# A change to a kernel

A Trainium2 kernel in Tile. Each change is traced through the code before it is run; then its result is given, and at the end why.

## The inputs

From the reference program:

~~~python
D_MODEL = 1024
BATCH = 1
SEQ = 512
DEPTH = 1
ATTN_GROUPS = ((128, 1), (512, 4), (2048, 16))
N_ATTN_GROUPS = len(ATTN_GROUPS)
HEADS_PER_GROUP = 6
ATTN_HEADS = N_ATTN_GROUPS * HEADS_PER_GROUP
HEAD_DIM = 64
ATTN_WIDTH = ATTN_HEADS * HEAD_DIM
ATTN_OUT_WIDTH = HEADS_PER_GROUP * HEAD_DIM
REL_BUCKETS = 32
REL_MAX_DISTANCE = 2048
POOL_WINDOWS = (2, 4, 8, 16)
POOL_WIDTH = D_MODEL
POOL_GROUP = POOL_WIDTH // len(POOL_WINDOWS)
SSD_INNER = D_MODEL
SSD_HEAD_DIM = 64
SSD_HEADS = SSD_INNER // SSD_HEAD_DIM
SSD_GROUPS = 2
SSD_STATE = 128
SSD_CONV = 4
SSD_CHUNK = 128
SSD_XBC = SSD_INNER + 2 * SSD_GROUPS * SSD_STATE
D_FF = 2816
FFN_CONV = 3
N_BRANCH = 3
NORM_EPS = 1e-6
IN_SPLIT_SIZES = (ATTN_WIDTH, ATTN_WIDTH, ATTN_WIDTH, POOL_WIDTH, SSD_INNER, SSD_XBC, SSD_HEADS, N_BRANCH * D_MODEL)
IN_WIDTH = sum(IN_SPLIT_SIZES)
kernel_name = "hybrid_gated_dilattn_pool_ssd_trunk"
~~~

The reference program's inputs, by name, type and shape:

~~~text
x: float32 [1, 512, 1024]
rel_bias: float32 [32, 18]
ln1_g: float32 [1, 1024]
w_in: float32 [1, 1024, 10128]
b_gate: float32 [1, 3072]
w_a: float32 [1, 384, 1024]
pool_w: float32 [1, 4, 256, 256]
pool_scale: float32 [1, 1024]
w_b: float32 [1, 1024, 1024]
ssd_conv_w: float32 [1, 4, 1536]
ssd_conv_b: float32 [1, 1536]
ssd_dt_bias: float32 [1, 16]
ssd_a_log: float32 [1, 16]
ssd_d: float32 [1, 16]
ssd_norm_w: float32 [1, 1024]
w_c: float32 [1, 1024, 1024]
w_o: float32 [1, 1024, 1024]
ln2_g: float32 [1, 1024]
ffn_w_up: float32 [1, 1024, 5632]
ffn_conv_w: float32 [1, 3, 5632]
ffn_conv_b: float32 [1, 5632]
ffn_w_down: float32 [1, 2816, 1024]
final_g: float32 [1024]
~~~

## The kernel

This version passes the check below.

~~~python
import math
from contextlib import ExitStack
import numpy as np
import concourse.bass as bass
import concourse.tile as tile
from concourse import mybir
from concourse._compat import with_exitstack
F32 = mybir.dt.float32
F32R = mybir.dt.float32r
AF = mybir.ActivationFunctionType
OP = mybir.AluOpType
AX = mybir.AxisListType
P = 128
S = 512
D = 1024
KD = D // P
EPS = 1e-6
HEADS = 6
DH = 64
AW = 1152
GROUPS = ((128, 1), (512, 4), (2048, 16))
BUCKETS = 32
MAXDIST = 2048
NEG = -1e30
SH = 16
DFF = 2816
KF = DFF // P
C_Q, C_K, C_V = 0, AW, 2 * AW
C_POOL = 3 * AW
C_Z = C_POOL + D
C_XBC = C_Z + D
C_DT = C_XBC + 1536
C_GATE = C_DT + SH
R_OFF = (0, 384, 640)
R_LEN = (384, 256, 256)
R_ALL = 896
STEPS = (1, 1, 4)
def _bucket(dist):
    half = BUCKETS // 2
    if dist < half:
        return dist
    large = half + int(math.log(dist / half) / math.log(MAXDIST / half) * (BUCKETS - half))
    return min(large, BUCKETS - 1)
def _constants():
    eye = np.eye(P, dtype=np.float32)
    tri = np.triu(np.ones((P, P), np.float32))
    hot = np.zeros((BUCKETS + 1, R_ALL), np.float32)
    for (window, dil), off, n, zero, step in zip(GROUPS, R_OFF, R_LEN, (255, 127, 127), STEPS):
        for j in range(n):
            rel = (zero - j) // step
            if (zero - j) % step == 0 and 0 <= rel <= window // dil:
                hot[_bucket(rel * dil), off + j] = 1.0
            else:
                hot[BUCKETS, off + j] = NEG
    ramp = np.ones((4, 16), np.float32)
    for g in range(4):
        w = 2 << g
        for t in range(w):
            ramp[g, t] = w / (t + 1.0)
    return {"c_eye": eye, "c_tri": tri, "c_hot": hot, "c_ramp": ramp}
class Job:
    def __init__(self, parts, k, c, body):
        self.parts, self.k, self.c, self.body = parts, k, c, body
        self.raw = self.split = None
        self.late = self.short = False
@with_exitstack
def trunk(ctx: ExitStack, tc, out, x, rel_bias, ln1_g, w_in, b_gate, w_a, pool_w, pool_scale, w_b,
          ssd_conv_w, ssd_conv_b, ssd_dt_bias, ssd_a_log, ssd_d, ssd_norm_w, w_c, w_o, ln2_g,
          ffn_w_up, ffn_conv_w, ffn_conv_b, ffn_w_down, final_g, c_eye, c_tri, c_hot, c_ramp):
    nc = tc.nc
    act, dve, pool, pe, sp = nc.scalar, nc.vector, nc.gpsimd, nc.tensor, nc.sync
    x, w_in, w_a, w_b, w_c, w_o = x[0], w_in[0], w_a[0], w_b[0], w_c[0], w_o[0]
    w_up, w_down = ffn_w_up[0], ffn_w_down[0]
    out = out[0]
    cpool = ctx.enter_context(tc.tile_pool(name="const", bufs=1))
    rows = ctx.enter_context(tc.tile_pool(name="rows", bufs=1))
    wraw = ctx.enter_context(tc.tile_pool(name="wraw", bufs=2))
    wspl = ctx.enter_context(tc.tile_pool(name="wspl", bufs=2))
    upool = ctx.enter_context(tc.tile_pool(name="upool", bufs=1))
    big = ctx.enter_context(tc.tile_pool(name="big", bufs=NBIG))
    alp = ctx.enter_context(tc.tile_pool(name="alp", bufs=6))
    ypool = ctx.enter_context(tc.tile_pool(name="ypool", bufs=2))
    tiny = ctx.enter_context(tc.tile_pool(name="tiny", bufs=8))
    psum = ctx.enter_context(tc.tile_pool(name="psum", bufs=4, space=bass.MemoryType.PSUM))
    dram = ctx.enter_context(tc.tile_pool(name="dram", bufs=1, space=bass.MemoryType.DRAM))
    if ORDERED:
        ctx.enter_context(tc.manual_schedule(engines=ORDERED))
    def T(name, dt=F32, shape=(P, S)):
        return big.tile(list(shape), dt, name=name, tag="t")
    def A(name):
        return alp.tile([P, S], F32, name=name, tag="al")
    def MM(name):
        return psum.tile([P, S], F32, name=name, tag="mm")
    def SM(name):
        return psum.tile([P, S], F32, name=name, tag="sm")
    def small(name, shape, dt=F32):
        return tiny.tile(list(shape), dt, name=name, tag="tiny")
    eye = cpool.tile([P, P], F32, name="eye")
    tri = cpool.tile([P, P], F32, name="tri")
    ones = cpool.tile([P, P], F32, name="ones")
    waiting, running = [], []
    second = []
    def flush():
        while second:
            second.pop(0)()
    def step():
        flush()
        for it in list(running):
            try:
                next(it)
            except StopIteration:
                running.remove(it)
        if waiting:
            it = waiting.pop(0)
            running.append(it)
            try:
                next(it)
            except StopIteration:
                running.remove(it)
    def after(n, it):
        for _ in range(n):
            yield
        yield from it
    def finish():
        while waiting or running:
            step()
    def fetch(job, cuts=1):
        raw = job.raw = wraw.tile([P, job.k, job.c], F32, name="raw", tag="raw")
        at = 0
        for src in job.parts:
            n = src.shape[-1] // cuts
            for i in range(cuts):
                sp.dma_start(raw[:, :, at:at + n], src[:, :, i * n:(i + 1) * n])
                at += n
    def split(job, cuts=1, later=False, eng=None, halves=False):
        k, c = job.k, job.c
        h = wspl.tile([P, k, c], F32R, name="wh", tag="wh")
        l = wspl.tile([P, k, c], F32R, name="wl", tag="wl")
        w = c // cuts
        job.split = h, l
        def high(i):
            o = slice(i * w, (i + 1) * w)
            act.copy(h[:, :, o], job.raw[:, :, o])
        def low(i):
            o = slice(i * w, (i + 1) * w)
            (eng or dve).tensor_tensor(l[:, :, o], job.raw[:, :, o], h[:, :, o].bitcast(F32),
                                       OP.subtract)
        def lows():
            for i in range(cuts):
                low(i)
                yield
        if halves:
            high(0)
            low(0)
            second.append(lambda: (high(1), low(1)))
            return
        for i in range(cuts):
            high(i)
        if later:
            return lows()
        for _ in lows():
            pass
    def wsrc(w, k0, k1, c0, c1):
        return w[k0 * P:k1 * P, c0:c1].rearrange("(k p) c -> p k c", p=P)
    def mm3(ps, wh, wl, xh, xl, ks, first=True, last=True, flip=False):
        n, total = 0, 3 * len(ks)
        for a, b in ((wh, xh), (wh, xl), (wl, xh)):
            for k in ks:
                l, r = (b(k), a(k)) if flip else (a(k), b(k))
                pe.matmul(ps, l, r, start=first and n == 0, stop=last and n == total - 1)
                n += 1
    def chunk_a(ps, ws, j, xh, xl, ks, lo=0, hi=S, k0=0):
        wh, wl = ws
        mm3(ps[:, lo:hi], lambda k: wh[:, k0 + k, j * P:(j + 1) * P],
            lambda k: wl[:, k0 + k, j * P:(j + 1) * P],
            lambda k: xh(k)[:, lo:hi], lambda k: xl(k)[:, lo:hi], ks)
    def jobs_a(w, c0, count, xh, xl, nk, evac, width=256):
        per = width // P
        for i in range(0, count, per):
            def body(ws, i=i):
                for j in range(per):
                    ps = MM("pa")
                    chunk_a(ps, ws, j, xh, xl, range(nk))
                    evac(i + j, ps)
                    if nk > 4 or j % 2:
                        step()
            yield Job([wsrc(w, 0, nk, c0 + i * P, c0 + i * P + width)], nk, width, body)
    def jobs_b(parts_of, c, xh, xl, nk, evac, kstep=4, mk=None, blocks=range(4), tail=0,
               turn_over=False):
        acc = {}
        starts = list(range(0, nk, kstep))
        held = []
        def use(k0, k1, ws, tb):
            wh, wl = ws
            mm3(acc[tb][:, :c], lambda k: wh[:, k - k0, :], lambda k: wl[:, k - k0, :],
                lambda k: xh(k, tb), lambda k: xl(k, tb), range(k0, k1),
                k0 == 0, k1 == nk, flip=True)
        for n, k0 in enumerate(starts):
            k1 = min(nk, k0 + kstep)
            def body(ws, n=n, k0=k0, k1=k1):
                if n == 0:
                    for tb in blocks:
                        acc[tb] = (mk or MM)("pb")
                late = n >= len(starts) - tail
                if late:
                    held.append((k0, k1, ws))
                if late and n < len(starts) - 1:
                    return
                for tb in blocks:
                    for a in (held if late else [(k0, k1, ws)]):
                        use(*a, tb)
                    if k1 == nk:
                        evac(tb, acc[tb])
                    if tb % 2:
                        step()
            job = Job(parts_of(k0, k1), k1 - k0, c, body)
            job.short = len(blocks) < 4
            if turn_over and n == len(starts) - 1:
                job.late = True
                def body(ws, job=job, inner=body):
                    late_split.append(job.prepare(later=True))
                    inner(ws)
                job.body = body
            yield job
    def rstd_of(ss, cols, n):
        sq, v, r, t, r2 = (small(nme, [P, cols]) for nme in ("sq", "v", "r", "rt", "r2"))
        dve.tensor_scalar(v, ss, 1.0 / n, EPS, OP.mult, OP.add)
        act.activation(sq, v, AF.Sqrt)
        dve.reciprocal(r, sq)
        if cols == 1:
            dve.scalar_tensor_tensor(t, r, v, r, OP.mult, OP.mult)
        else:
            dve.tensor_mul(t, r, r)
            dve.tensor_mul(t, t, v)
        dve.tensor_scalar(t, t, -0.5, 1.5, OP.mult, OP.add)
        dve.tensor_mul(r2, t, r)
        return r2
    def squares(eng, src, ss):
        junk = T("junk")
        if eng is act:
            act.activation(junk, src, AF.Square, accum_out=ss)
        else:
            dve.scalar_tensor_tensor(junk, src, 1.0, src, OP.mult, OP.mult, accum_out=ss)
    def grow(src):
        g = rows.tile([P, D], F32, name="grow", tag="grow")
        sp.dma_start(g, src.partition_broadcast(P))
        return g
    def norm_turn(us, uh, ul, tb):
        for h in range(2):
            ps = SM("uT")
            for j in range(4):
                pe.transpose(ps[:, j * P:(j + 1) * P], us[h][:, j * P:(j + 1) * P], eye)
            pv = ps.rearrange("p (j t) -> p j t", j=4)
            hh = uh[:, 4 * h:4 * h + 4, tb * P:(tb + 1) * P]
            act.copy(hh, pv)
            dve.tensor_sub(ul[:, 4 * h:4 * h + 4, tb * P:(tb + 1) * P], pv, hh.bitcast(F32))
    def norm_early(t, g):
        ss, v0, xg = small("ss", [P, 1]), cpool.tile([P, 1], F32, name=f"v0_{len(V0)}"), T("xg")
        squares(act, t, ss)
        dve.tensor_scalar(v0, ss, 1.0 / D, EPS, OP.mult, OP.add)
        pool.tensor_tensor(xg, t, g[:, :S], OP.mult)
        V0.append(v0)
        return v0, xg
    def norm_late(t, g, v0, outs):
        ss, v, sq, r, rt = (small(n, [P, 1]) for n in ("ss", "v", "sq", "r", "rt"))
        squares(act, t, ss)
        xg = T("xg")
        dve.tensor_tensor(xg, t, g[:, S:], OP.mult)
        dve.scalar_tensor_tensor(v, ss, 1.0 / D, v0, OP.mult, OP.add)
        act.activation(sq, v, AF.Sqrt)
        yield xg
        dve.reciprocal(r, sq)
        dve.scalar_tensor_tensor(rt, r, v, r, OP.mult, OP.mult)
        dve.tensor_scalar(rt, rt, -0.5, 1.5, OP.mult, OP.add)
        for o, src in outs(xg):
            dve.tensor_scalar(o, src, r, rt, OP.mult, OP.mult)
    V0 = []
    uh = upool.tile([P, KD, S], F32R, name="uh", tag="uh")
    ul = upool.tile([P, KD, S], F32R, name="ul", tag="ul")
    def uhk(k):
        return uh[:, k, :]
    def ulk(k):
        return ul[:, k, :]
    def columns(specs, name):
        total = sum(n for _, n in specs)
        r = T(name + "r")
        c = cpool.tile([P, total], F32, name=name)
        at, offs = 0, []
        for src, n in specs:
            sp.dma_start(r[at:at + n, :P], src)
            offs.append(at)
            at += n
        def turn():
            ps = SM(name + "p")
            pe.transpose(ps[:, :total], r[:total, :P], eye[:total, :total])
            dve.tensor_copy(c, ps[:, :total])
        return c, offs, turn
    bias = []
    def bias_rows():
        relb, hot = T("relb"), [T(f"hot{i}") for i in range(2)]
        dve.memset(relb[:, :18], 1.0)
        sp.dma_start(relb[:BUCKETS, :18], rel_bias)
        sp.dma_start(hot[0][:BUCKETS + 1, :S], c_hot[:, :S])
        sp.dma_start(hot[1][:BUCKETS + 1, :R_ALL - S], c_hot[:, S:])
        def part(tiles, lo, n):
            i = lo // S
            return tiles[i][:, lo - i * S:lo - i * S + n]
        def rows():
            rv = [T(f"rv{i}") for i in range(2)]
            rd = dram.tile([HEADS, R_ALL], F32, name="rdram")
            ps_r = [SM("psr0"), SM("psr1")]
            for g, (off, n) in enumerate(zip(R_OFF, R_LEN)):
                lo = off
                while lo < off + n:
                    m = min(off + n, (lo // S + 1) * S) - lo
                    pe.matmul(part(ps_r, lo, m)[:HEADS], relb[:BUCKETS + 1, 6 * g:6 * g + 6],
                              part(hot, lo, m)[:BUCKETS + 1], start=True, stop=True)
                    lo += m
            for i in range(2):
                m = (S, R_ALL - S)[i]
                dve.tensor_copy(rv[i][:HEADS, :m], ps_r[i][:HEADS, :m])
                sp.dma_start(rd[:, i * S:i * S + m], rv[i][:HEADS, :m])
            for i in range(6):
                b = T(f"b{i}")
                spans = ((0, 256, 0),) if i < 3 else ((1, P, 0), (2, P, 256))
                for g, width, at in spans:
                    src = bass.AP(tensor=rd.tensor, offset=rd.offset + R_OFF[g] + 2 * (i % 3) * R_ALL,
                                  ap=[[1, P], [R_ALL, 2], [1, width]])
                    sp.dma_start(b[:, at:at + 2 * width].rearrange("p (h c) -> p h c", h=2), src)
                bias.append(b)
            return
            yield
        return rows
    def bias_of(g, h):
        if g == 0:
            return bias[h // 2][:, (h % 2) * 256:(h % 2) * 256 + 256]
        o = 256 * (g - 1) + (h % 2) * P
        return bias[3 + h // 2][:, o:o + P]
    def perm(ap, g):
        return ap if g == 0 else ap.rearrange("p (j r) -> p r j", r=4)
    def grouped(ap, g):
        return ap.rearrange("p (r j) -> p r j", r=4)[:, :, ::-1]
    def blocked(ap, g):
        return ap.rearrange("p (r j) -> p r j", r=4) if g == 0 else perm(ap, g)
    def plain(ap, g):
        return ap if g == 0 else ap.rearrange("p (r j) -> p r j", r=4)
    dtr = cpool.tile([P, 4, SH], F32, name="dtr")
    V, QK, OT, NM, LS = {}, {}, {}, {}, {}
    def v_jobs(g):
        extra = SH if g == 0 else 0
        def parts(k0, k1):
            c = C_V + 384 * g
            r = [wsrc(w_in, k0, k1, c, c + 384)]
            if extra:
                r.append(wsrc(w_in, k0, k1, C_DT, C_DT + SH))
            return r
        def evac(tb, ps):
            t = T(f"v{g}")
            (act.copy if tb % 2 else dve.tensor_copy)(t[:, :384], ps[:, :384])
            if extra:
                dve.tensor_copy(dtr[:, tb, :], ps[:, 384:400])
            if g == 0:
                V[g, tb] = t
                return
            if tb == 0:
                for n in range(4):
                    V[g, n] = T(f"vr{g}")
            for n in range(4):
                sp.dma_start(V[g, n][32 * tb:32 * tb + 32, :384], t[n:P:4, :384])
        return jobs_b(parts, 384 + extra, lambda k, tb: uh[:, k, tb * P:(tb + 1) * P],
                      lambda k, tb: ul[:, k, tb * P:(tb + 1) * P], KD, evac)
    def qk_jobs(g):
        for i in range(3):
            def body(ws, i=i):
                for j, which in enumerate("qk"):
                    ps = MM("pqk")
                    chunk_a(ps, ws, j, uhk, ulk, range(KD))
                    t = T(f"{which}{g}")
                    if which == "q":
                        act.mul(grouped(t, g), blocked(ps, g), 0.125)
                    else:
                        dve.tensor_copy(plain(t, g), perm(ps, g))
                    QK[which, g, i] = t
                    step()
            cq, ck = C_Q + 384 * g + i * P, C_K + 384 * g + i * P
            yield Job([wsrc(w_in, 0, KD, cq, cq + P), wsrc(w_in, 0, KD, ck, ck + P)], KD, 256, body)
    def attend(g):
        nm = cpool.tile([P, 4, HEADS], F32, name=f"nm{g}")
        ls = cpool.tile([P, 4, HEADS], F32, name=f"ls{g}")
        if g == 0:
            banks = [[(1, 0, 2), (2, 1, 2)], [(3, 2, 2), (0, 0, 1)]]
        else:
            banks = [[(n, n, 1) for n in range(4)]]
        outs, probs, scores = {}, {}, {}
        def item(h, nb, bank):
            c, hh = h // 2, h % 2
            b = bias_of(g, h)
            off, spans = 0, []
            for n, kb, w in bank:
                spans.append((n, kb, w, off))
                off += w * P
            if hh == 0:
                q, k = QK["q", g, c], QK["k", g, c]
                pss = [SM("ps"), SM("ps")]
                for n, kb, w, o in spans:
                    for i in range(2):
                        r = slice(DH * i, DH * i + DH)
                        pe.matmul(pss[i][:, o:o + w * P], q[r, n * P:(n + 1) * P],
                                  k[r, kb * P:(kb + w) * P], start=True, stop=True)
                scores[c, nb] = pss
            ps = scores[c, nb][hh]
            total = off
            sb = T("sb")
            if g == 0 and total == 384:
                dve.tensor_tensor(sb[:, :256], ps[:, :256], b, OP.add)
                dve.tensor_tensor(sb[:, 256:384], ps[:, 256:384], b[:, P:], OP.add)
                for n, kb, w, off in spans:
                    dve.tensor_reduce(nm[:, n, h:h + 1], sb[:, off:off + w * P],
                                      AX.X, OP.max, negate=True)
            else:
                n = len(bank)
                dve.tensor_tensor(sb.rearrange("p (n c) -> p n c", n=n),
                                  ps.rearrange("p (n c) -> p n c", n=n),
                                  b.unsqueeze(1).to_broadcast([P, n, S // n]), OP.add)
                n0 = bank[0][0]
                dve.tensor_reduce(nm[:, n0:n0 + n, h], sb.rearrange("p (n c) -> p n c", n=n),
                                  AX.X, OP.max, negate=True)
            for n, kb, w, off in spans:
                act.activation(sb[:, off:off + w * P], sb[:, off:off + w * P], AF.Exp,
                               bias=nm[:, n, h:h + 1], accum_out=ls[:, n, h:h + 1])
            yield
            yield
            pt = SM("pt")
            for o in range(0, total, P):
                pe.transpose(pt[:, o:o + P], sb[:, o:o + P], eye)
            (act.copy if h % 2 else dve.tensor_copy)(sb[:, :total], pt[:, :total])
            probs[h, nb] = sb
            if h % 2 == 0:
                return
            yield
            if c not in outs:
                outs[c] = SM("po")
            po = outs[c]
            for n, kb, w, off in spans:
                for i in range(w):
                    for hh in range(2):
                        pe.matmul(po[DH * hh:DH * hh + DH, n * P:(n + 1) * P],
                                  V[g, kb + i][:, (2 * c + hh) * DH:(2 * c + hh + 1) * DH],
                                  probs[2 * c + hh, nb][:, off + i * P:off + (i + 1) * P],
                                  start=i == 0, stop=i == w - 1)
            if nb == len(banks) - 1:
                o = T(f"o{g}")
                act.copy(blocked(o, g), grouped(po, g))
                OT[g, c] = o
        def stats():
            for src, store, nme in ((nm, NM, "nmT"), (ls, LS, "lsT")):
                ps = SM("pst")
                for n in range(4):
                    pe.transpose(ps[:HEADS, n * P:(n + 1) * P], src[:, n, :], eye)
                t = T(nme)
                dve.tensor_copy(blocked(t[:HEADS], g), grouped(ps[:HEADS], g))
                store[g] = t
            return
            yield
        for c in range(3):
            for nb, bank in enumerate(banks):
                for hh in range(2):
                    waiting.append(item(2 * c + hh, nb, bank))
        waiting.append(after(2, stats()))
    AO = []
    def combine():
        mm, den, tmp = T("mmin"), T("den"), T("dtmp")
        yield
        dve.tensor_tensor(mm[:HEADS], NM[0][:HEADS], NM[1][:HEADS], OP.min)
        dve.tensor_tensor(mm[:HEADS], mm[:HEADS], NM[2][:HEADS], OP.min)
        for g in range(3):
            n = NM[g][:HEADS]
            dve.tensor_tensor(n, mm[:HEADS], n, OP.subtract)
            act.activation(n, n, AF.Exp)
        yield
        for g in range(3):
            n, l = NM[g][:HEADS], LS[g][:HEADS]
            dve.tensor_tensor(tmp[:HEADS] if g else den[:HEADS], n, l, OP.mult)
            if g:
                dve.tensor_tensor(den[:HEADS], den[:HEADS], tmp[:HEADS], OP.add)
        yield
        dve.reciprocal(tmp[:HEADS], den[:HEADS])
        wd = dram.tile([3, HEADS, S], F32, name="wd")
        for g in range(3):
            n = NM[g][:HEADS]
            pool.tensor_tensor(n, n, tmp[:HEADS], OP.mult)
            sp.dma_start(wd[g], n)
        yield
        for c in range(3):
            for g in range(3):
                wb = T("wb")
                for hh in range(2):
                    sp.dma_start(wb[DH * hh:DH * hh + DH, :],
                                 wd[g, 2 * c + hh, :].partition_broadcast(DH))
                pool.tensor_tensor(OT[g, c], OT[g, c], wb, OP.mult)
                if (3 * c + g) % 2:
                    yield
    def split_o(c):
        for g in (1, 2):
            dve.tensor_tensor(OT[0, c], OT[0, c], OT[g, c], OP.add)
        ah, al = T("ah", F32R), T("al", F32R)
        act.copy(ah, OT[0, c])
        AO.append((ah, al))
        yield
        dve.tensor_sub(al, OT[0, c], ah.bitcast(F32))
    ramp = cpool.tile([P, 4, 16], F32, name="ramp")
    DP, YB = {}, {}
    def pool_evac(m, ps):
        g = m // 2
        w = 2 << g
        u = T("pu")
        act.copy(u, ps)
        cur, sh = u, 1
        while sh < w:
            nxt = T("psw")
            pool.tensor_tensor(nxt[:, sh:], cur[:, sh:], cur[:, :S - sh], OP.add)
            pool.tensor_copy(nxt[:, :sh], cur[:, :sh])
            cur, sh = nxt, sh * 2
        pool.tensor_tensor(cur[:, :w], cur[:, :w], ramp[:, g, :w], OP.mult)
        def later():
            yield
            d = T("pd")
            dve.scalar_tensor_tensor(d, cur, 1.0 / w, u, OP.mult, OP.subtract)
            dh, dl = T("pdh", F32R), T("pdl", F32R)
            act.copy(dh, d)
            dve.tensor_sub(dl, d, dh.bitcast(F32))
            DP[m] = (dh, dl)
        running.append(later())
    def pool_out_job():
        def body(ws):
            for m in range(8):
                g, j = m // 2, m % 2
                ps = MM("ppw")
                chunk_a(ps, ws, j, lambda k: DP[2 * g + k][0], lambda k: DP[2 * g + k][1], range(2),
                        k0=2 * g)
                yh, yl = T("ybh", F32R), T("ybl", F32R)
                sc = col[:, o_ps + m:o_ps + m + 1]
                act.mul(yh, ps, sc)
                dve.scalar_tensor_tensor(yl, ps, sc, yh.bitcast(F32), OP.mult, OP.subtract)
                YB[m] = (yh, yl)
                if m % 4 == 3:
                    step()
        yield Job([pool_w[0].rearrange("g (k p) d -> p (g k) d", p=P)], 8, 256, body)
    XS, YT, Y = {}, {}, {}
    def xbc_evac(m, ps):
        if m < 8:
            if m % 4 == 0:
                Y[m // 4] = ypool.tile([P, 4, S], F32, name="xs", tag="xs")
            t = Y[m // 4][:, m % 4, :]
        else:
            t = T("xcv")
        act.activation(t, ps, AF.Identity, bias=col[:, o_cb + m:o_cb + m + 1],
                       scale=col[:, o_cw + 36 + m:o_cw + 36 + m + 1])
        for k in range(3):
            sh = 3 - k
            dve.scalar_tensor_tensor(t[:, sh:], ps[:, :S - sh],
                                     col[:, o_cw + 12 * k + m:o_cw + 12 * k + m + 1],
                                     t[:, sh:], OP.mult, OP.add)
        XS[m] = t
    n16 = 4 * SH
    cst = {}
    def ssd_prep():
        f = lambda nme: cst.setdefault(nme, cpool.tile([P, n16], F32, name=nme))
        b16 = cpool.tile([P, 2, SH], F32, name="b16")
        for i, src in enumerate((ssd_dt_bias, ssd_a_log)):
            sp.dma_start(b16[:, i, :], src[0].partition_broadcast(P))
        dr, gr = T("dr"), T("gr")
        sp.dma_start(dr[:8, S - 2:], ssd_d[0].rearrange("(c h) -> c h", h=2))
        sp.dma_start(gr[:8, :P], ssd_norm_w[0].rearrange("(c p) -> c p", p=P))
        yield
        dve.tensor_copy(dr[:8, :P].rearrange("p (h d) -> p h d", h=2),
                        dr[:8, S - 2:].unsqueeze(2).to_broadcast([8, 2, DH]))
        dgc = cst["dgc"] = cpool.tile([P, 16], F32, name="dgc")
        v4 = lambda t: t.rearrange("p (a b) -> p a b", a=4)
        bc = lambda i: b16[:, i, :].unsqueeze(1).to_broadcast([P, 4, SH])
        xx, t, u, s, zz, dtv, a = (f(nme) for nme in ("dtx", "dtt", "dtu", "dts", "dtz", "dtv", "dta"))
        dve.tensor_tensor(v4(xx), dtr, bc(0), OP.add)
        dve.scalar_tensor_tensor(t, xx, -1.0, xx, OP.mult, OP.max)
        act.activation(t, t, AF.Exp, scale=-1.0)
        act.activation(b16[:, 1, :], b16[:, 1, :], AF.Exp)
        yield
        dve.tensor_scalar(u, t, 2.0, None, OP.add)
        dve.reciprocal(u, u)
        dve.tensor_mul(s, t, u)
        dve.tensor_mul(zz, s, s)
        dve.tensor_scalar(u, zz, 2.0 / 17, 2.0 / 15, OP.mult, OP.add)
        for d in (13, 11, 9, 7, 5, 3, 1):
            dve.tensor_mul(u, u, zz)
            dve.tensor_scalar(u, u, 2.0 / d, None, OP.add)
        dve.tensor_mul(u, u, s)
        dve.scalar_tensor_tensor(dtv, xx, 0.0, u, OP.max, OP.add)
        dve.scalar_tensor_tensor(v4(a), v4(dtv), -1.0, bc(1), OP.mult, OP.mult)
        yield
        yield
        ps = SM("pcs")
        pe.matmul(ps[:, :n16], tri, a, start=True, stop=True)
        pe.matmul(ps[:, n16:2 * n16], ones, a, start=True, stop=True)
        for i, r in enumerate((dr, gr)):
            pe.transpose(ps[:, 2 * n16 + 8 * i:2 * n16 + 8 * i + 8], r[:8, :P], eye[:8, :8])
        dve.tensor_copy(dgc, ps[:, 2 * n16:2 * n16 + 16])
        acs, tot, dec = (f(nme) for nme in ("acs", "tot", "dec"))
        dve.tensor_copy(acs, ps[:, :n16])
        dve.tensor_copy(tot, ps[:, n16:2 * n16])
        dve.tensor_tensor(dec, tot, acs, OP.subtract)
        act.activation(dec, dec, AF.Exp)
        act.activation(tot, tot, AF.Exp)
        yield
        pt = SM("pact")
        for c in range(4):
            pe.transpose(pt[:SH, c * P:(c + 1) * P], acs[:, c * SH:(c + 1) * SH], eye)
        at, et = T("acst"), T("east")
        dve.tensor_copy(at[:SH], pt[:SH])
        ad = cst["ad"] = dram.tile([SH, S], F32, name="ad")
        sp.dma_start(ad, at[:SH])
        act.activation(et[:SH], pt[:SH], AF.Exp)
        ed = cst["ed"] = dram.tile([SH, S], F32, name="ed")
        sp.dma_start(ed, et[:SH])
    def hb(t, c, h0, n=8):
        return t[:, c * SH + h0:c * SH + h0 + n].unsqueeze(2).to_broadcast([P, n, DH])
    def h3(t):
        return t.rearrange("p (h d) -> p h d", h=8)
    btok, prev, done = {}, {}, set()
    def btok_item(gi):
        ps = SM("pbt")
        for c in range(4):
            pe.transpose(ps[:, c * P:(c + 1) * P], XS[8 + gi][:, c * P:(c + 1) * P], eye)
        t = btok[gi] = T("btok")
        act.copy(t, ps)
        return
        yield
    def ssd_item(c, gi):
        cs = slice(c * P, (c + 1) * P)
        dtv, acs, dec, tot, ad, ed = (cst[n] for n in ("dtv", "acs", "dec", "tot", "ad", "ed"))
        als = []
        for q in range(2):
            al = A("al")
            h0 = 8 * gi + 4 * q
            sp.dma_start(al.rearrange("p (h l) -> p h l", h=4), ad[h0:h0 + 4, cs].partition_broadcast(P))
            als.append(al)
        if c:
            ea = T("ea")
            for i in range(2):
                h0 = 8 * gi + i
                sp.dma_start(ea[DH * i:DH * i + DH].rearrange("p (j l) -> p j l", j=4),
                             ed[h0:h0 + 8 - i:2, cs].partition_broadcast(DH))
        ps = SM("pxs")
        for j in range(4):
            pe.transpose(ps[:, j * P:(j + 1) * P], XS[4 * gi + j][:, cs], eye)
        xc = T("xc")
        dve.tensor_tensor(h3(xc), h3(ps), hb(dtv, c, 8 * gi), OP.mult)
        y = Y[gi][:, :, cs]
        pcb = SM("pcb")
        pe.matmul(pcb[:, :P], XS[8 + gi][:, cs], XS[10 + gi][:, cs], start=True, stop=True)
        cbt = T("cbt", F32, (P, P))
        dve.tensor_tensor(cbt, pcb[:, :P], tri, OP.mult)
        if c < 3:
            xd = T("xd")
            pool.tensor_tensor(h3(xd), h3(xc), hb(dec, c, 8 * gi), OP.mult)
        yield
        for q in range(2):
            a3 = als[q].rearrange("p (h l) -> p h l", h=4)
            for j in range(4):
                i = c * SH + 8 * gi + 4 * q + j
                dve.tensor_scalar(a3[:, j, :], a3[:, j, :], acs[:, i:i + 1], 0.0, OP.subtract, OP.min)
            act.activation(als[q], als[q], AF.Exp)
        yield
        for q in range(2):
            a3 = als[q].rearrange("p (h l) -> p h l", h=4)
            dve.tensor_tensor(a3, a3, cbt.unsqueeze(1).to_broadcast([P, 4, P]), OP.mult)
        yield
        if c and c < 3:
            nw = T("st")
            pool.tensor_tensor(h3(nw), h3(prev[gi]), hb(tot, c, 8 * gi), OP.mult)
        yield
        py = SM("py")
        for j in range(4):
            for i in range(2):
                o, lo = (2 * j + i) * DH, (2 * j + i) % 4 * P
                pe.matmul(py[DH * i:DH * i + DH, j * P:(j + 1) * P], xc[:, o:o + DH],
                          als[j // 2][:, lo:lo + P], start=True, stop=True)
        by_j = lambda t: t.rearrange("p (j l) -> p j l", j=4)
        if c:
            po = SM("pyo")
            for j in range(4):
                pe.matmul(po[:, j * P:(j + 1) * P], prev[gi][:, j * P:(j + 1) * P], XS[10 + gi][:, cs],
                          start=True, stop=True)
            dve.tensor_tensor(ea, po, ea, OP.mult)
            dve.tensor_tensor(ea, ea, py, OP.add)
        for j in range(4):
            m = 4 * gi + j
            dve.scalar_tensor_tensor(y[:, j, :], y[:, j, :], cst["dgc"][:, m:m + 1],
                                     by_j(ea if c else py)[:, j, :], OP.mult, OP.add)
        done.add((c, gi))
        if c < 3:
            pst = SM("pst")
            pe.matmul(pst, btok[gi][:, cs], xd, start=True, stop=True)
            if c == 0:
                nw = T("st")
                act.copy(nw, pst)
            else:
                dve.tensor_tensor(nw, nw, pst, OP.add)
            prev[gi] = nw
    def ssd_start():
        for m in (8, 9, 0, 1, 2, 3, 10, 4, 5, 6, 7, 11):
            act.activation(XS[m], XS[m], AF.Silu)
        for gi in range(2):
            waiting.append(btok_item(gi))
        for c, gi, gap in SSD_ORDER:
            waiting.append(ssd_item(c, gi))
            for _ in range(gap):
                waiting.append(iter(()))
        for c in range(3):
            waiting.append(split_o(c))
    SQ = {0: [], 1: []}
    def z_jobs(gi):
        def evac(j, ps):
            t = T("zs")
            act.activation(t, ps, AF.Silu)
            running.append(gated(gi, j, t))
        return jobs_a(w_in, C_Z + S * gi, 4, uhk, ulk, KD, evac)
    def gated(gi, j, z):
        yield
        while (3, gi) not in done:
            yield
        y = Y[gi][:, j, :]
        dve.tensor_tensor(y, y, z, OP.mult)
        sq = T("sq")
        act.activation(sq, y, AF.Square)
        yield
        SQ[gi].append(sq)
        if len(SQ[gi]) > 1:
            (dve if len(SQ[gi]) == 4 else pool).tensor_tensor(SQ[gi][0], SQ[gi][0], sq, OP.add)
    def y_norm(gi):
        while len(SQ[gi]) < 4:
            yield
        yield
        ps = SM("pss")
        for tb in range(4):
            pe.matmul(ps[:, tb:tb + 1], SQ[gi][0][:, tb * P:(tb + 1) * P], ones[:, :1],
                      start=True, stop=True)
        r = rstd_of(ps[:, :4], 4, S)
        dg = T("dg")
        dve.tensor_tensor(dg.rearrange("p (b t) -> p b t", b=4), eye.unsqueeze(1).to_broadcast([P, 4, P]),
                          r.unsqueeze(2).to_broadcast([P, 4, P]), OP.mult)
        yield
        ps = SM("prb")
        pe.matmul(ps, ones, dg, start=True, stop=True)
        for j in range(4):
            y, m = Y[gi][:, j, :], 4 * gi + j
            dve.scalar_tensor_tensor(y, y, cst["dgc"][:, 8 + m:9 + m], ps, OP.mult, OP.mult)
            yh, yl = T("yth", F32R), T("ytl", F32R)
            act.copy(yh, y)
            YT[m] = (yh, yl)
            if j % 2:
                yield
                for q in (m - 1, m):
                    dve.tensor_sub(YT[q][1], Y[gi][:, q % 4, :], YT[q][0].bitcast(F32))
    MG, MH, SG = {}, {}, {}
    def gate_jobs(b, lo=0, hi=8):
        def evac(m, ps):
            s = SG[b, lo + m] = T("sg")
            o = o_bg + 8 * b + lo + m
            act.activation(s, ps, AF.Sigmoid, bias=col[:, o:o + 1])
        return jobs_a(w_in, C_GATE + b * D + lo * P, hi - lo, uhk, ulk, KD, evac)
    def branch_jobs(b, w, parts, nk, last=False):
        def evac(m, ps):
            s = SG[b, m]
            dve.tensor_tensor(s, s, ps, OP.mult)
            if m not in MG:
                MG[m] = s
                return
            (dve if last else pool).tensor_tensor(MG[m], MG[m], s, OP.add)
            if last:
                h, l = T("mgh", F32R), T("mgl", F32R)
                act.copy(h, MG[m])
                dve.tensor_sub(l, MG[m], h.bitcast(F32))
                MH[m] = (h, l)
        return jobs_a(w, 0, 8, lambda k: parts[k][0], lambda k: parts[k][1], nk, evac,
                      width=256 if nk > 4 else 512)
    X1 = {}
    nxt = {}
    late, late_split = [], []
    def load_x1():
        nxt["g2"] = grow(ln2_g[0])
        for tb in range(4):
            for h in range(2):
                t = X1[tb, h] = T("x1")
                sp.dma_start(t, x[tb * P:(tb + 1) * P, h * S:(h + 1) * S])
    def wo_jobs(pair, h):
        def evac(tb, ps):
            t = X1[tb, h]
            dve.tensor_tensor(t, t, ps, OP.add)
            if h == 0:
                nxt[tb] = norm_early(t, nxt["g2"])
                return
            if "uh" not in nxt:
                nxt["uh"] = upool.tile([P, KD, S], F32R, name="uh2", tag="uh")
                nxt["ul"] = upool.tile([P, KD, S], F32R, name="ul2", tag="ul")
            v0, xg0 = nxt[tb]
            us = [T("u0"), T("u1")]
            it = norm_late(t, nxt["g2"], v0, lambda xg1: ((us[0], xg0), (us[1], xg1)))
            next(it)
            def rest():
                next(it, None)
                yield
                norm_turn(us, nxt["uh"], nxt["ul"], tb)
            if pair == 0:
                r = rest()
                next(r)
                running.append(after(1, r))
            elif tb == 2:
                r2 = rest()
                next(r2)
                late.append(r2)
            else:
                late.append(rest())
                late_split.pop(0)()
        return jobs_b(lambda k0, k1: [wsrc(w_o, k0, k1, h * S, h * S + S)], S,
                      lambda k, tb: MH[k][0][:, tb * P:(tb + 1) * P],
                      lambda k, tb: MH[k][1][:, tb * P:(tb + 1) * P], KD, evac,
                      blocks=(2 * pair, 2 * pair + 1), turn_over=pair == 1 and h == 1)
    ACTS = {}
    wide = []
    ff = {}
    def ff_cols():
        ff["c0"], (ff["w0"],), t0 = columns([
            (ffn_conv_w[0].rearrange("k (c p) -> (k c) p", p=P)[0:128], 128)], "fcol0")
        ff["c1"], (ff["w1"], ff["b"]), t1 = columns([
            (ffn_conv_w[0].rearrange("k (c p) -> (k c) p", p=P)[128:132], 4),
            (ffn_conv_b[0].rearrange("(c p) -> c p", p=P), 44)], "fcol1")
        def turn():
            yield
            yield
            t0()
            t1()
        running.append(turn())
    def fw(k, m):
        i = 44 * k + m
        return ff["c0"][:, i:i + 1] if i < 128 else ff["c1"][:, i - 128:i - 127]
    HC = {}
    def up_evac(m, ps):
        t = HC[m] = T("hc")
        act.activation(t, ps, AF.Identity, bias=ff["c1"][:, ff["b"] + m:ff["b"] + m + 1], scale=fw(2, m))
        for k in range(2):
            sh = 2 - k
            dve.scalar_tensor_tensor(t[:, sh:], ps[:, :S - sh], fw(k, m), t[:, sh:], OP.mult, OP.add)
        if m < KF:
            act.activation(t, t, AF.Silu)
            return
        a = HC[m - KF]
        pool.tensor_tensor(a, a, t, OP.mult)
        def later():
            yield
            k = m - KF
            if k == 0:
                wide.extend(ypool.tile([P, 4, S], F32R, name=n, tag="xs") for n in ("fh", "fl"))
            h, l = (t[:, k, :] for t in wide) if k < 4 else (T("fh", F32R), T("fl", F32R))
            act.copy(h, a)
            dve.tensor_sub(l, a, h.bitcast(F32))
            ACTS[k] = (h, l)
        running.append(later())
    def up_jobs():
        held = []
        def opening(job, half):
            def body(ws):
                uh2, ul2 = nxt["uh"], nxt["ul"]
                low = job.prepare(later=True) if half == 0 else None
                if half == 0:
                    next(late[1])
                pss = [MM("pu") for _ in range(2)]
                def product(a, b, i):
                    for j in range(2):
                        for k in range(KD):
                            pe.matmul(pss[j][:, :256], a[:, k, j * P:(j + 1) * P], b[:, k, :256],
                                      start=i + k == 0, stop=i == 2 and k == KD - 1)
                product(ws[0], uh2, 0)
                product(ws[0], ul2, 1)
                next(late.pop(0), None)
                if low:
                    low()
                product(ws[1], uh2, 2)
                for j in range(2):
                    held.append((ws, j, pss[j], KF * half + j))
                if half == 0:
                    return
                for n, (ws_, j, ps, m) in enumerate(held):
                    chunk_a(ps, ws_, j, lambda k: uh2[:, k, :], lambda k: ul2[:, k, :], range(KD), 256, S)
                    if n == 1:
                        job.prepare()
                    up_evac(m, ps)
                    step()
            return body
        for p in range(KF // 2):
            for half in range(2):
                def body(ws, p=p, half=half):
                    uh2, ul2 = nxt["uh"], nxt["ul"]
                    for j in range(2):
                        ps = MM("pu")
                        chunk_a(ps, ws, j, lambda k: uh2[:, k, :], lambda k: ul2[:, k, :], range(KD))
                        up_evac(KF * half + 2 * p + j, ps)
                        step()
                c = half * DFF + p * 256
                job = Job([wsrc(w_up, 0, KD, c, c + 256)], KD, 256, body)
                if p == 0:
                    job.late = True
                    job.body = opening(job, half)
                yield job
    fin = {}
    def down_jobs(h):
        def evac(tb, ps):
            t = X1[tb, h]
            dve.tensor_tensor(t, t, ps, OP.add)
            if h == 0:
                fin[tb] = norm_early(t, fin["g"])
                return
            v0, xg0 = fin[tb]
            for _ in norm_late(t, fin["g"], v0, lambda xg1: ((xg1, xg1), (xg0, xg0))):
                xg1 = _
            for i, o in ((1, xg1), (0, xg0)):
                sp.dma_start(out[tb * P:(tb + 1) * P, i * S:(i + 1) * S], o)
        return jobs_b(lambda k0, k1: [wsrc(w_down, k0, k1, h * S, h * S + S)], S,
                      lambda k, tb: ACTS[k][0][:, tb * P:(tb + 1) * P],
                      lambda k, tb: ACTS[k][1][:, tb * P:(tb + 1) * P], KF, evac,
                      mk=(MM, SM)[h], tail=2 if h else 0)
    class Call:
        def __init__(self, fn):
            self.fn = fn
    def program():
        yield from jobs_a(w_in, C_POOL, 8, uhk, ulk, KD, pool_evac)
        yield Call(lambda: waiting.append(rows_of_bias()))
        yield from gate_jobs(1)
        yield from pool_out_job()
        yield from branch_jobs(1, w_b, YB, 8)
        for g in range(3):
            yield from v_jobs(g)
            yield from qk_jobs(g)
            yield Call(lambda g=g: attend(g))
            if g == 0:
                yield Call(lambda: waiting.insert(5, ssd_prep()))
        yield Call(lambda: waiting.append(combine()))
        yield from jobs_a(w_in, C_XBC, 12, uhk, ulk, KD, xbc_evac)
        for i, job in enumerate(gate_jobs(0)):
            if i == 0:
                job.body = lambda ws, inner=job.body: (ssd_start(), inner(ws))
            yield job
        many = {"a": branch_jobs(0, w_a, AO, 3), "g": gate_jobs(2),
                "Z": z_jobs(0), "z": z_jobs(1)}
        for token in MIX:
            if token in many:
                yield next(many[token])
            else:
                yield Call(lambda i=int(token): waiting.append(y_norm(i)))
        yield Call(finish)
        yield from branch_jobs(2, w_c, YT, 8, last=True)
        yield Call(load_x1)
        for pair in range(2):
            for h in range(2):
                yield from wo_jobs(pair, h)
            if pair == 0:
                yield Call(ff_cols)
        yield from up_jobs()
        yield Call(lambda: fin.setdefault("g", grow(final_g)))
        yield Call(finish)
        yield from down_jobs(0)
        yield from down_jobs(1)
    jobs = list(program())
    weights = [j for j in jobs if isinstance(j, Job)]
    xin, warm = {}, small("warm", [P, 1])
    dve.memset(ones, 1.0)
    dve.memset(warm, 1.0)
    act.activation(warm, warm, AF.Sqrt)
    first = [MM("pa") for _ in range(4)]
    def warm_up(n):
        for i in range(n):
            pe.matmul(first[3][:, :P], ones, ones, start=True, stop=True)
    def load_x(tb):
        for h in range(2):
            t = xin[tb, h] = T("xin")
            sp.dma_start(t, x[tb * P:(tb + 1) * P, h * S:(h + 1) * S])
    load_x(0)
    g8, g1 = T("g8"), cpool.tile([P, KD], F32, name="g1")
    sp.dma_start(g8[:KD, :P], ln1_g[0].rearrange("(k p) -> k p", p=P))
    sp.dma_start(eye, c_eye)
    load_x(1)
    fetch(weights[0], 2)
    fetch(weights[1])
    load_x(2)
    load_x(3)
    sp.dma_start(ramp, c_ramp.partition_broadcast(P))
    col, (o_cw, o_cb, o_bg, o_ps), turn = columns([
        (ssd_conv_w[0].rearrange("k (c p) -> (k c) p", p=P), 48),
        (ssd_conv_b[0].rearrange("(c p) -> c p", p=P), 12),
        (b_gate[0].rearrange("(c p) -> c p", p=P), 24),
        (pool_scale[0].rearrange("(c p) -> c p", p=P), 8)], "col")
    sp.dma_start(tri, c_tri)
    rows_of_bias = bias_rows()
    def row_squares(tb, ss, n=1, eng=dve):
        for i in range(n):
            squares(act, xin[tb + i, 0], ss[:, i:i + 1])
            squares(eng, xin[tb + i, 1], ss[:, n + i:n + i + 1])
        dve.tensor_tensor(ss[:, :n], ss[:, :n], ss[:, n:2 * n], OP.add)
        return ss[:, :n]
    def x_block(tb, k):
        return xin[tb, k // 4][:, (k % 4) * P:(k % 4 + 1) * P]
    def turned(k, lo, ps):
        hh = uh[:, k, lo:lo + 256]
        act.mul(hh, ps, g1[:, k:k + 1])
        dve.scalar_tensor_tensor(ul[:, k, lo:lo + 256], ps, g1[:, k:k + 1], hh.bitcast(F32),
                                 OP.mult, OP.subtract)
    def begin(n, lo, hi, between=lambda early: None):
        wh, wl = weights[n].split
        order = [(wh, uh, 0)]
        for k in range(1, KD):
            order += [(wh, uh, k), (wh, ul, k - 1)]
        order.append((wh, ul, KD - 1))
        for part in (order, [(wl, uh, k) for k in range(KD)]):
            for a, b, k in part:
                for j in range(2):
                    pe.matmul(first[2 * n + j][:, lo:hi], a[:, k, j * P:(j + 1) * P], b[:, k, lo:hi],
                              start=a is wh and b is uh and k == 0, stop=a is wl and k == KD - 1)
            between(part is order)
        if hi == S:
            for j in range(2):
                pool_evac(2 * n + j, first[2 * n + j])
                step()
    warm_up(WARM)
    diag = [T("diag") for _ in range(2)]
    banks = [SM("uT") for _ in range(4)]
    def bank(k):
        return banks[k % 4][:, (k // 4) * 256:(k // 4) * 256 + 256]
    def turn_scale(tb, k):
        pe.matmul(bank(k)[:, tb * P:(tb + 1) * P], x_block(tb, k), diag[tb][:, :P], start=True, stop=True)
    for tb in range(2):
        r = rstd_of(row_squares(tb, small("ss", [P, 2]), eng=(dve, act)[tb]), 1, D)
        dve.tensor_scalar(diag[tb][:, :P], eye, r, None, OP.mult)
        if tb == 0:
            for k in range(KD):
                turn_scale(0, k)
    pe.transpose(first[2][:, :KD], g8[:KD, :P], eye[:KD, :KD])
    dve.tensor_copy(g1, first[2][:, :KD])
    split(weights[0], 2, eng=pool)
    for k in range(KD):
        turn_scale(1, k % 2 * 4 + k // 2)
    for k in range(KD):
        turned(k, 0, bank(k))
    low = split(weights[1], 2, later=True)
    ss = row_squares(2, small("ss", [P, 4]), 2)
    next(low)
    r = rstd_of(ss, 2, D)
    for tb in (2, 3):
        for h in range(2):
            t = xin[tb, h]
            if h:
                dve.tensor_scalar(t, t, r[:, tb - 2:tb - 1], None, OP.mult)
            else:
                act.mul(t, t, r[:, tb - 2:tb - 1])
    next(low)
    begin(0, 0, 256)
    def turns(early):
        if not early:
            return
        for k in range(4):
            banks[k] = SM("uT")
        for k in range(KD):
            for tb in range(2):
                pe.transpose(bank(k)[:, tb * P:(tb + 1) * P], x_block(2 + tb, k), eye)
        for k in range(KD):
            turned(k, 256, bank(k))
    begin(1, 0, 256, turns)
    turn()
    fetch(weights[2])
    fetch(weights[3])
    begin(0, 256, S)
    split(weights[2])
    begin(1, 256, S)
    n = 0
    for job in jobs:
        if not isinstance(job, Job):
            job.fn()
            continue
        flush()
        if n >= 2:
            def prepare(n=n, later=False):
                low = None
                if n + 1 < len(weights) and weights[n + 1].split is None:
                    if later or weights[n].short or not HALVES[0] <= n < HALVES[1]:
                        low = split(weights[n + 1], later=True)
                    else:
                        split(weights[n + 1], 2, halves=True)
                def rest():
                    for _ in low or ():
                        pass
                    for m in (n + 2, n + 3):
                        if m < len(weights) and weights[m].raw is None:
                            fetch(weights[m])
                if later:
                    return rest
                rest()
            if job.late:
                job.prepare = prepare
            else:
                prepare()
            job.body(job.split)
        n += 1
    finish()
from concourse.engine_type import EngineType
ORDERED = {EngineType.PE, EngineType.Activation, EngineType.DVE, EngineType.Pool}
NBIG = 52
HALVES = 0, 34
MIX = "gggZZ0zzg1aa"
SSD_ORDER = ((0, 0, 1), (1, 0, 1), (0, 1, 1), (2, 0, 1), (1, 1, 1), (3, 0, 1), (2, 1, 1), (3, 1, 1))
WARM = 12
_INS = ['x', 'rel_bias', 'ln1_g', 'w_in', 'b_gate', 'w_a', 'pool_w', 'pool_scale', 'w_b',
        'ssd_conv_w', 'ssd_conv_b', 'ssd_dt_bias', 'ssd_a_log', 'ssd_d', 'ssd_norm_w', 'w_c',
        'w_o', 'ln2_g', 'ffn_w_up', 'ffn_conv_w', 'ffn_conv_b', 'ffn_w_down', 'final_g']
def kernel(**inputs):
    import concourse.bacc as _bacc
    from concourse.bass_utils import run_bass_kernel_spmd as _run
    nc = _bacc.Bacc("TRN2", target_bir_lowering=False, num_devices=1, dynamic_dma_scratch_size=1024)
    arrays, args = {}, {}
    def put(name, a):
        a = np.ascontiguousarray(a)
        arrays[f"in_{name}_dram"] = a
        args[name] = nc.dram_tensor(f"in_{name}_dram", a.shape, mybir.dt.from_np(a.dtype),
                                    kind="ExternalInput").ap()
    for name in _INS:
        put(name, inputs[name])
    for name, a in _constants().items():
        put(name, a)
    o = nc.dram_tensor("out_0_dram", (1, S, D), F32, kind="ExternalOutput").ap()
    with tile.TileContext(nc) as tc:
        trunk(tc, o, **args)
    r = _run(nc, [arrays], core_ids=[0])
    return r.results[0]["out_0_dram"]
~~~

## The check

Each version is built for the chip and then run in the instruction-level simulator with its race detector on. The run must end, and the outputs must be finite and agree with the reference within bounds. A version can fail by a data race, a semaphore race, a deadlock, NaN or inf, wrong values, a read of memory that it has not written, or a refusal by the build. The simulator fills memory that was never written with NaN and refuses most reads of bytes that still belong to an earlier tile. Tile gives a tile its slot at its first write; tiles of one tag take their slots in the order in which the code first writes them, while other ready work may be reordered; a deadlock over slots is found when the kernel is built.

## Change 1, to the kernel above

~~~diff
--- before.py
+++ after.py
@@ -99,6 +99,14 @@
     tri = cpool.tile([P, P], F32, name="tri")
     ones = cpool.tile([P, P], F32, name="ones")
     waiting, running = [], []
+    FREE = ()
+    def fill(items):
+        for it in items:
+            at = next((i for i, w in enumerate(waiting) if w is FREE), None)
+            if at is None:
+                waiting.append(it)
+            else:
+                waiting[at] = it
     second = []
     def flush():
         while second:
@@ -111,7 +119,7 @@
             except StopIteration:
                 running.remove(it)
         if waiting:
-            it = waiting.pop(0)
+            it = iter(waiting.pop(0))
             running.append(it)
             try:
                 next(it)
@@ -462,11 +470,8 @@
                 store[g] = t
             return
             yield
-        for c in range(3):
-            for nb, bank in enumerate(banks):
-                for hh in range(2):
-                    waiting.append(item(2 * c + hh, nb, bank))
-        waiting.append(after(2, stats()))
+        fill([item(2 * c + hh, nb, bank) for c in range(3) for nb, bank in enumerate(banks)
+              for hh in range(2)] + [after(2, stats())])
     AO = []
     def combine():
         mm, den, tmp = T("mmin"), T("den"), T("dtmp")
@@ -500,6 +505,7 @@
                 pool.tensor_tensor(OT[g, c], OT[g, c], wb, OP.mult)
                 if (3 * c + g) % 2:
                     yield
+            running.append(after(1, split_o(c)))
     def split_o(c):
         for g in (1, 2):
             dve.tensor_tensor(OT[0, c], OT[0, c], OT[g, c], OP.add)
@@ -713,9 +719,7 @@
         for c, gi, gap in SSD_ORDER:
             waiting.append(ssd_item(c, gi))
             for _ in range(gap):
-                waiting.append(iter(()))
-        for c in range(3):
-            waiting.append(split_o(c))
+                waiting.append(FREE)
     SQ = {0: [], 1: []}
     def z_jobs(gi):
         def evac(j, ps):
@@ -942,12 +946,11 @@
             yield Call(lambda g=g: attend(g))
             if g == 0:
                 yield Call(lambda: waiting.insert(5, ssd_prep()))
-        yield Call(lambda: waiting.append(combine()))
-        yield from jobs_a(w_in, C_XBC, 12, uhk, ulk, KD, xbc_evac)
-        for i, job in enumerate(gate_jobs(0)):
-            if i == 0:
-                job.body = lambda ws, inner=job.body: (ssd_start(), inner(ws))
-            yield job
+            if g == 1:
+                yield from jobs_a(w_in, C_XBC, 12, uhk, ulk, KD, xbc_evac)
+                yield Call(ssd_start)
+        yield Call(lambda: fill([after(2, combine())]))
+        yield from gate_jobs(0)
         many = {"a": branch_jobs(0, w_a, AO, 3), "g": gate_jobs(2),
                 "Z": z_jobs(0), "z": z_jobs(1)}
         for token in MIX:
@@ -1112,7 +1115,7 @@
 ORDERED = {EngineType.PE, EngineType.Activation, EngineType.DVE, EngineType.Pool}
 NBIG = 52
 HALVES = 0, 34
-MIX = "gggZZ0zzg1aa"
+MIX = "ZZ0zz1ggggaa"
 SSD_ORDER = ((0, 0, 1), (1, 0, 1), (0, 1, 1), (2, 0, 1), (1, 1, 1), (3, 0, 1), (2, 1, 1), (3, 1, 1))
 WARM = 12
 _INS = ['x', 'rel_bias', 'ln1_g', 'w_in', 'b_gate', 'w_a', 'pool_w', 'pool_scale', 'w_b',
~~~

### Trace

1. The diff by hunk.
- Helpers: `FREE = ()` and `fill`, which puts items into FREE entries of `waiting` or appends them.
- `step`: `iter(...)` around the popped entry.
- `attend`: queues items and stats through `fill`.
- `combine`: launches `after(1, split_o(c))` after each c. This touches OT, AO and tag "t" tiles.
- `ssd_start`: appends FREE gaps and no longer queues `split_o`.
- `program`: the XBC jobs and `ssd_start` move between groups 1 and 2. `combine` enters through `after(2, ...)`. The gate 0 jobs lose their wrapper.
- `MIX` becomes "ZZ0zz1ggggaa".

2. Helpers and `step`. `w is FREE` compares with the same bound object, and generators never match it. `iter(generator)` is the generator itself, so `running.remove(it)` still finds it. `iter(())` ends at its first `next` and is removed. This closes.

3. Queue before `ssd_start`. `attend(0)` queues 12 items plus stats, and `waiting.insert(5, ssd_prep())` makes 14 entries. `v_jobs(1)` has two bodies with a `step()` at tb 1 and 3, so 4 steps. `qk_jobs(1)` has three bodies of two steps, so 6. Ten pops leave 4. `attend(1)` appends 7, giving 11. XBC is six jobs of two columns, and `nk > 4` steps on each, so 12 steps. The queue is empty when `ssd_start` runs.

4. Does `ssd_start` find its inputs? `ssd_prep` is popped on the sixth step after `attend(0)` and resumes on each following step. It ends within about six more, and 22 steps pass. So `cst` is full, "ad" and "ed" included. XS[0..11] are set in `xbc_evac` inside the bodies that precede `Call(ssd_start)`. Closed by `XS[m] = t`.

5. Queue after `ssd_start`. It holds two btok entries and eight pairs of ssd_item and FREE: 18. `v_jobs(2)` and `qk_jobs(2)` take 10 steps, popping btok 0, btok 1, (0,0), gap, (1,0), gap, (0,1), gap, (2,0), gap. Eight entries remain: (1,1), F, (3,0), F, (2,1), F, (3,1), F. `attend(2)` has six items and stats. Items 0 to 3 take the four gaps; items 4, 5 and stats are appended. `combine` finds no gap and is appended. The order is (1,1), i0, (3,0), i1, (2,1), i2, (3,1), i3, i4, i5, stats, combine.

6. SSD recurrence. An item has four yields; `prev[gi] = nw` is set in its fifth segment and read in a later item's fourth or fifth. (0,0) popped at t sets it at t+4; (1,0) popped at t+2 reads it at t+5. In the middle, (1,1) is popped at t+8 just after (0,1) sets prev at t+8, and reads at t+11. Last, (2,1) at t+12 sets at t+16 and (3,1) at t+14 reads at t+18. This holds.

7. Attention pairs. i1 comes two steps after i0, and reads `probs` three segments later, after i0's transposes. `scores` is filled by i0's first segment. Stats is popped at step 11 and `after(2, ...)` runs it at step 13, after the last `nm` writes at step 10. `combine` reads NM[2] at step 15. No gap here.

8. `combine`, counting step 1 as the first `step()` of gate 0. It is popped at step 12, and two yields of `after` use 12 and 13. The remaining segments are:
- 14: the tile calls; 15: the minima; 16: `den`; 17: the reciprocal and `wd`.
- 18: products 0 and 1, where `(3 * c + g) % 2` yields.
- 19: product 2, launch split_o(0), product 3, yield.
- 20: products 4 and 5, yield.
- 21: launch split_o(1), products 6 and 7, yield.
- 22: product 8, launch split_o(2), end.

9. When is split_o(2) complete? `for it in list(running)` iterates a copy, so the entry appended during step 22 first runs at step 23. There `after(1, ...)` yields. Step 24 runs the two additions, `act.copy(ah, OT[0, c])`, `AO.append((ah, al))` and its yield. Only step 25 would issue `dve.tensor_sub(al, OT[0, c], ah.bitcast(F32))`.

10. How many steps precede the first "a" body? Gate 0 is four jobs of two steps: 8. "ZZ" is two jobs of two columns: 4, total 12. "0" only appends `y_norm`. "zz" gives 4, total 16. "1" adds none. "gggg" is four jobs of two: 8, total 24. `flush()` and `prepare` in the main loop take no step, and `Call(finish)` comes after the whole of MIX. So exactly 24 steps have run when the "a" body begins.

11. What does that body read? `branch_jobs(0, w_a, AO, 3)` has width 512, so four columns. `parts[k]` exists for k = 2, since AO[2] was appended at step 24; no Python index error covers the case. `mm3` first multiplies by `xh`, then runs `(wh, xl)` with `xl(2)` = AO[2][1], which is `al`. No instruction has written this tile. `if nk > 4 or j % 2` with nk = 3 steps only after column j = 1, so columns 0 and 1 both use `al` before step 25 issues its subtraction. A later write in program order is not a dependency for an earlier read: the read has no producer at all. AO[0] and AO[1] are whole: their subtractions fall at steps 22 and 24.

12. Could the count be off by one? `step` resumes running entries before it pops, so the pop at step 12 counts as combine's first `next`, as counted. y_norm(0) is appended after step 12's pop and does not delay combine. Step 13 of `waiting` therefore does not matter. A single extra step would have completed the write; none is printed.

13. Slots of tag "t", 52 of them. Near step 6 a rough live count is MG 8, SG 6, OT 6, NM and LS 4, bias 2, V 4, QK 4, conv tiles 3, btok 1, prev 2, probabilities 3, SSD temporaries 6: 49. Near step 24: MG 8, both SG sets 16, YT 16, OT 4, AO about 5: 49. Both are tight but below 52, and no count found exceeds it. These counts are approximate, so a slot cycle is not wholly excluded. `ypool` keeps its two "xs" tiles, and "al" keeps the same two-step spacing.

14. `MIX` counts. Four "g" for four gate jobs, two each of "Z", "z" and "a". No iterator runs dry. y_norm(1) reads SQ[1] only after `len(SQ[gi]) < 4` clears, and `gated` waits on `done`. Closed.

15. Weighing. The certain fault is step 11: the first "a" job's matmuls read the low part of AO[2], which nothing has written before it. It lies in program order, so every schedule meets it. A slot deadlock is only possible. The forecast is failure by a read of unwritten memory; the same read could instead surface as NaN, less likely given how the check treats such bytes.

Verdict before the run: it reads memory that it has not written, or goes out of bounds (chance of passing: 4 in 100).

### Result

The version read memory that it had not written, or went out of bounds.

~~~text
RuntimeError: Attempt to read data for sbuf tensor al_4735 (id: 518) accessed memory that's potentially conflicting with
  - wb_4659 (line 89, id: 509)
~~~

## Trying a fix

Step 11 found it: `al_4735` is `split_o`'s low part, read before its write. Its bytes last belonged to `wb_4659`; both come from pool `big`, unlike the `al` of `ssd_item`. The extra wait in `after(1, split_o(c))` puts the subtraction at step 25, past 24 available.

~~~diff
--- before.py
+++ after.py
@@ -506,5 +506,5 @@
                 if (3 * c + g) % 2:
                     yield
-            running.append(after(1, split_o(c)))
+            running.append(split_o(c))
     def split_o(c):
         for g in (1, 2):
~~~

Appended during step 22, `split_o(2)` now adds and copies at step 23 and subtracts at step 24, before the first "a" body. All three products of a `c` still precede its additions in program order, so data stay ordered. The margin is zero steps, but the count is fixed by the code. Each `ah` and `al` starts one step earlier, while OT tiles end earlier too; a slot deadlock among the 52 remains the small risk. Chance of passing: 90 in 100.

The patched version passed the check.

The pass, in the simulator and not on a chip, confirms that one step sufficed and that the check finds no second fault. The patch cures the order: the low part of c = 2 is written at step 24, with no step spare. It gives up the one-step pause between the last product and the additions. By count, `after(1, combine())` would gain a step too; that was not run.

## Why change 1 failed

By the check's rule, memory must be written before it is read, and most reads of bytes that still belong to an earlier tile are refused. Before the change, `split_o` was queued in `ssd_start`, ahead of the 24 steps: popped at 19 to 21, its last subtraction fell at 22. The fault is in the program and not only in the check: by the code, a chip's matmul would take whatever those bytes hold as the correction term (not run).

The trace in hindsight. The forecast was right, by the right cause. Step 11 decided it, resting on the counts of steps 8 to 10, and the recount agrees; AO[0] and AO[1] are indeed written at 22 and 24. Step 13 rests on rough estimates. The result settles its doubt as far as the message goes: a refused read appears to come from the simulator, so the build likely found no slot cycle, and the patched version built as well. Step 12's remark that one extra step would suffice is borne out by the patched version, which gains exactly one.

To carry over. When hand-stepped generators are rescheduled, count the steps to the last write of each published tuple, not to its append, against the steps before the first consumer. Here the tuple is visible one step before its second tile is written.
